# Filler matmuls that keep the TensorE clock up around the last expert of layer 1

A Trainium2 kernel in raw Bass, reviewed for correctness before it was run.

## The reference

~~~python
import jax
import jax.numpy as jnp
from jax import lax
import numpy as np
D_MODEL = 1024
BATCH = 1
SEQ = 256
DEPTH = 2
CTX_LEN = 256
GRID_W = 64
EPS = 1e-6
MLA_HEADS = 4
MLA_Q_RANK = 256
MLA_KV_RANK = 128
MLA_NOPE = 64
MLA_ROPE = 32
MLA_V = 64
ROPE_BASE = 10000.0
Q_BLOCK = 128
NA_HEADS = 4
NA_DIM = 64
NA_KR = 8
NA_KC = 16
ML_HEADS = 4
ML_QK = 64
ML_V = 128
ML_CHUNK = 128
N_EXPERTS = 16
D_EXPERT = 1024
EC_FACTOR = 2
MLA_W = MLA_HEADS * MLA_V
NA_W = NA_HEADS * NA_DIM
ML_W = ML_HEADS * ML_V
IN_SIZES = (MLA_Q_RANK, MLA_KV_RANK, MLA_ROPE,
            NA_W, NA_W, NA_W,
            ML_HEADS * ML_QK, ML_HEADS * ML_QK, ML_W, ML_W, 4 * ML_HEADS,
            3 * D_MODEL)
D_IN = sum(IN_SIZES)
kernel_name = 'hybrid_mla_natten_mlstm_ecmoe_diffusion'
def rmsnorm(x, g):
    xf = x.astype(jnp.float32)
    xf = xf * lax.rsqrt(jnp.mean(jnp.square(xf), axis=-1, keepdims=True) + EPS)
    return (xf * g.astype(jnp.float32)).astype(x.dtype)
def split_in(z):
    offs = np.cumsum(IN_SIZES)[:-1].tolist()
    return jnp.split(z, offs, axis=-1)
def rope_2d(n):
    t = jnp.arange(n)
    pos = jnp.stack([t // GRID_W, t % GRID_W], axis=-1).astype(jnp.float32)
    nf = MLA_ROPE // 4
    inv = ROPE_BASE ** (-jnp.arange(nf, dtype=jnp.float32) / nf)
    ang = pos[..., None] * inv
    return jnp.cos(ang), jnp.sin(ang)
def apply_rope_2d(x, cos, sin):
    xs = x.reshape(x.shape[:-1] + (2, 2, MLA_ROPE // 4))
    x1, x2 = xs[..., 0, :], xs[..., 1, :]
    cos, sin = cos.astype(x.dtype), sin.astype(x.dtype)
    out = jnp.stack([x1 * cos - x2 * sin, x1 * sin + x2 * cos], axis=-2)
    return out.reshape(x.shape)
def mla_queries(cq, g_q, w_uq, cos, sin):
    q = jnp.einsum('bnr,rhe->bnhe', rmsnorm(cq, g_q), w_uq)
    q_nope, q_rope = q[..., :MLA_NOPE], q[..., MLA_NOPE:]
    if cos is not None:
        q_rope = apply_rope_2d(q_rope, cos[:, None], sin[:, None])
    return jnp.concatenate([q_nope, q_rope], axis=-1)
def mla_keys_values(ckv, kr, g_kv, w_ukv, cos, sin):
    kv = jnp.einsum('bnr,rhe->bnhe', rmsnorm(ckv, g_kv), w_ukv)
    k_nope, v = kv[..., :MLA_NOPE], kv[..., MLA_NOPE:]
    if cos is not None:
        kr = apply_rope_2d(kr, cos, sin)
    k_rope = jnp.broadcast_to(kr[:, :, None, :], k_nope.shape[:3] + (MLA_ROPE,))
    return jnp.concatenate([k_nope, k_rope], axis=-1), v
def block_attention(q, k, v):
    B, n, H, E = q.shape
    scale = E ** -0.5
    qb = jnp.moveaxis(q.reshape(B, n // Q_BLOCK, Q_BLOCK, H, E), 1, 0)
    def one_block(q_blk):
        s = jnp.einsum('bqhe,bkhe->bhqk', q_blk, k).astype(jnp.float32) * scale
        p = jax.nn.softmax(s, axis=-1).astype(v.dtype)
        return jnp.einsum('bhqk,bkhv->bqhv', p, v)
    o = lax.map(one_block, qb)
    return jnp.moveaxis(o, 0, 1).reshape(B, n, H, v.shape[-1])
def neighbourhood_attention(q, k, v, k_ctx, v_ctx, rpb):
    B, n, H, d = q.shape
    rows = n // GRID_W
    kr = min(NA_KR, rows)
    scale = d ** -0.5
    grid = lambda t: t.reshape(B, rows, GRID_W, H, d)
    qg, kg, vg = grid(q), grid(k), grid(v)
    cols = jnp.arange(GRID_W)
    col_idx = jnp.clip(cols - NA_KC // 2, 0, GRID_W - NA_KC)[:, None] + jnp.arange(NA_KC)[None, :]
    dc = col_idx - cols[:, None]
    n_loc = kr * NA_KC
    def one_row(r):
        rs = jnp.clip(r - kr // 2, 0, rows - kr)
        q_r = lax.dynamic_index_in_dim(qg, r, axis=1, keepdims=False)
        k_win = lax.dynamic_slice_in_dim(kg, rs, kr, axis=1)[:, :, col_idx]
        v_win = lax.dynamic_slice_in_dim(vg, rs, kr, axis=1)[:, :, col_idx]
        dr = rs + jnp.arange(kr) - r
        bias = rpb[:, dr[:, None, None] + NA_KR - 1, dc[None] + NA_KC - 1]
        bias = jnp.transpose(bias, (0, 2, 1, 3)).reshape(H, GRID_W, n_loc).astype(jnp.float32)
        s_loc = jnp.einsum('bwhd,biwjhd->bhwij', q_r, k_win).reshape(B, H, GRID_W, n_loc)
        s_ctx = jnp.einsum('bwhd,bchd->bhwc', q_r, k_ctx)
        s = jnp.concatenate([s_loc.astype(jnp.float32) * scale + bias,
                             s_ctx.astype(jnp.float32) * scale], axis=-1)
        p = jax.nn.softmax(s, axis=-1).astype(v.dtype)
        p_loc = p[..., :n_loc].reshape(B, H, GRID_W, kr, NA_KC)
        return (jnp.einsum('bhwij,biwjhd->bwhd', p_loc, v_win)
                + jnp.einsum('bhwc,bchd->bwhd', p[..., n_loc:], v_ctx))
    o = lax.map(one_row, jnp.arange(rows))
    return jnp.moveaxis(o, 0, 1).reshape(B, n, H, d)
def mlstm_scan(q, k, v, i_pre, f_pre, state, with_out):
    B, H, n, _ = q.shape
    nc = n // ML_CHUNK
    chunks = lambda t: jnp.moveaxis(t.reshape((B, H, nc, ML_CHUNK) + t.shape[3:]), 2, 0)
    tri = jnp.tril(jnp.ones((ML_CHUNK, ML_CHUNK), dtype=bool))
    def step(carry, inp):
        C, nv, m = carry
        qc, kc, vc, ic, fc = inp
        b = jnp.cumsum(jax.nn.log_sigmoid(fc), axis=-1)
        bL = b[..., -1]
        w_log = bL[..., None] - b + ic
        m_new = jnp.maximum(bL + m, jnp.max(w_log, axis=-1))
        decay = jnp.exp(bL + m - m_new)
        w = jnp.exp(w_log - m_new[..., None])
        C_new = decay[..., None, None] * C + jnp.einsum('bhs,bhsv,bhsk->bhvk', w, vc, kc)
        n_new = decay[..., None] * nv + jnp.einsum('bhs,bhsk->bhk', w, kc)
        new = (C_new, n_new, m_new)
        if not with_out:
            return new, None
        d_log = jnp.where(tri, b[..., :, None] - b[..., None, :] + ic[..., None, :], -jnp.inf)
        inter = b + m[..., None]
        m_t = jnp.maximum(inter, jnp.max(d_log, axis=-1))
        a = jnp.exp(inter - m_t)
        s = jnp.einsum('bhtk,bhsk->bhts', qc, kc) * jnp.exp(d_log - m_t[..., None])
        num = a[..., None] * jnp.einsum('bhvk,bhtk->bhtv', C, qc) + jnp.einsum('bhts,bhsv->bhtv', s, vc)
        den = a * jnp.einsum('bhk,bhtk->bht', nv, qc) + jnp.sum(s, axis=-1)
        h = num / jnp.maximum(jnp.abs(den), jnp.exp(-m_t))[..., None]
        return new, h
    state, hs = lax.scan(step, state, (chunks(q), chunks(k), chunks(v), chunks(i_pre), chunks(f_pre)))
    if not with_out:
        return state, None
    return state, jnp.moveaxis(hs, 0, 2).reshape(B, H, n, ML_V)
def mlstm_bidir(mq, mk, mv, mg, mq_c, mk_c, mv_c, mg_c, b_ml, ctx_out):
    def prep(q, k, v, g):
        B, n, _ = q.shape
        th = lambda t, dd: jnp.transpose(t.reshape(B, n, ML_HEADS, dd), (0, 2, 1, 3)).astype(jnp.float32)
        gates = jnp.transpose((g + b_ml).astype(jnp.float32).reshape(B, n, 4, ML_HEADS), (2, 0, 3, 1))
        return th(q, ML_QK), th(k, ML_QK) * (ML_QK ** -0.5), th(v, ML_V), gates
    q, k, v, g = prep(mq, mk, mv, mg)
    qc, kc, vc, gc = prep(mq_c, mk_c, mv_c, mg_c)
    B = q.shape[0]
    zero = (jnp.zeros((B, ML_HEADS, ML_V, ML_QK), jnp.float32),
            jnp.zeros((B, ML_HEADS, ML_QK), jnp.float32),
            jnp.zeros((B, ML_HEADS), jnp.float32))
    fl = lambda t: jnp.flip(t, axis=2)
    s_f, hc_f = mlstm_scan(qc, kc, vc, gc[0], gc[1], zero, ctx_out)
    _, h_f = mlstm_scan(q, k, v, g[0], g[1], s_f, True)
    s_b, hc_b = mlstm_scan(fl(qc), fl(kc), fl(vc), fl(gc[2]), fl(gc[3]), zero, ctx_out)
    _, h_b = mlstm_scan(fl(q), fl(k), fl(v), fl(g[2]), fl(g[3]), s_b, True)
    h = jnp.transpose(h_f + fl(h_b), (0, 2, 1, 3))
    if not ctx_out:
        return h, None
    return h, jnp.transpose(hc_f + fl(hc_b), (0, 2, 1, 3))
def mlstm_output(h, o, g_ml):
    hn = rmsnorm(h, g_ml.reshape(ML_HEADS, ML_V)).reshape(o.shape[:2] + (ML_W,))
    return hn.astype(o.dtype) * jax.nn.sigmoid(o)
def merge(a, b, m, gates, w_br_mla, w_br_na, w_br_ml, w_out):
    g_a, g_b, g_m = jnp.split(jax.nn.sigmoid(gates), 3, axis=-1)
    flat = lambda t: t.reshape(t.shape[:2] + (-1,))
    y = g_a * (flat(a) @ w_br_mla) + g_b * (flat(b) @ w_br_na) + g_m * (m @ w_br_ml)
    return y @ w_out
def token_mixers(h, hc, w_in, g_q, g_kv, w_uq, w_ukv, rpb, b_ml, g_ml,
                 w_br_mla, w_br_na, w_br_ml, w_out, ctx_out):
    n = h.shape[1]
    (cq, ckv, kr, nq, nk, nv, mq, mk, mv, mo, mg, bg) = split_in(h @ w_in)
    (cq_c, ckv_c, kr_c, nq_c, nk_c, nv_c, mq_c, mk_c, mv_c, mo_c, mg_c, bg_c) = split_in(hc @ w_in)
    cos, sin = rope_2d(n)
    k_c, v_c = mla_keys_values(ckv_c, kr_c, g_kv, w_ukv, None, None)
    k_l, v_l = mla_keys_values(ckv, kr, g_kv, w_ukv, cos, sin)
    a = block_attention(mla_queries(cq, g_q, w_uq, cos, sin),
                        jnp.concatenate([k_c, k_l], axis=1), jnp.concatenate([v_c, v_l], axis=1))
    nh = lambda t: t.reshape(t.shape[:2] + (NA_HEADS, NA_DIM))
    b = neighbourhood_attention(nh(nq), nh(nk), nh(nv), nh(nk_c), nh(nv_c), rpb)
    m, m_c = mlstm_bidir(mq, mk, mv, mg, mq_c, mk_c, mv_c, mg_c, b_ml, ctx_out)
    y = merge(a, b, mlstm_output(m, mo, g_ml), bg, w_br_mla, w_br_na, w_br_ml, w_out)
    if not ctx_out:
        return y, None
    a_c = block_attention(mla_queries(cq_c, g_q, w_uq, None, None), k_c, v_c)
    b_c = block_attention(nh(nq_c), nh(nk_c), nh(nv_c))
    y_c = merge(a_c, b_c, mlstm_output(m_c, mo_c, g_ml), bg_c, w_br_mla, w_br_na, w_br_ml, w_out)
    return y, y_c
def expert_choice_ffn(h, w_router, w1, w3, w2):
    B, n, _ = h.shape
    cap = EC_FACTOR * n // N_EXPERTS
    aff = jax.nn.softmax((h @ w_router).astype(jnp.float32), axis=-1)
    g, idx = lax.top_k(jnp.swapaxes(aff, 1, 2), cap)
    bidx = jnp.arange(B)[:, None, None]
    xs = h[bidx, idx]
    hid = jax.nn.silu(jnp.einsum('becd,edf->becf', xs, w1)) * jnp.einsum('becd,edf->becf', xs, w3)
    y = jnp.einsum('becf,efd->becd', hid, w2) * g[..., None].astype(h.dtype)
    return jnp.zeros_like(h).at[bidx, idx].add(y)
def setup_inputs(seed: int = 0) -> dict:
    key = jax.random.key(seed)
    ks = iter(jax.random.split(key, 32))
    nrm = lambda shape, scale: jax.random.normal(next(ks), shape, jnp.float32) * scale
    L, D = DEPTH, D_MODEL
    f_bias = jnp.linspace(3.0, 6.0, ML_HEADS)
    gate_base = jnp.concatenate([jnp.zeros(ML_HEADS), f_bias, jnp.zeros(ML_HEADS), f_bias])
    return {
        'x': nrm((BATCH, SEQ, D), 1.0),
        'c': nrm((BATCH, D), 1.0),
        'ctx': nrm((BATCH, CTX_LEN, D), 1.0),
        'c_ctx': nrm((D,), 1.0),
        'w_mod': nrm((L, D, 6 * D), 0.5 * D ** -0.5),
        'b_mod': nrm((L, 6 * D), 0.02),
        'g_pre1': 1.0 + nrm((L, D), 0.02),
        'g_post1': 1.0 + nrm((L, D), 0.02),
        'g_pre2': 1.0 + nrm((L, D), 0.02),
        'g_post2': 1.0 + nrm((L, D), 0.02),
        'w_in': nrm((L, D, D_IN), D ** -0.5),
        'g_q': 1.0 + nrm((L, MLA_Q_RANK), 0.02),
        'g_kv': 1.0 + nrm((L, MLA_KV_RANK), 0.02),
        'w_uq': nrm((L, MLA_Q_RANK, MLA_HEADS, MLA_NOPE + MLA_ROPE), MLA_Q_RANK ** -0.5),
        'w_ukv': nrm((L, MLA_KV_RANK, MLA_HEADS, MLA_NOPE + MLA_V), MLA_KV_RANK ** -0.5),
        'rpb': nrm((L, NA_HEADS, 2 * NA_KR - 1, 2 * NA_KC - 1), 0.1),
        'b_ml_gates': gate_base + nrm((L, 4 * ML_HEADS), 0.1),
        'g_ml': 1.0 + nrm((L, ML_W), 0.02),
        'w_br_mla': nrm((L, MLA_W, D), MLA_W ** -0.5),
        'w_br_na': nrm((L, NA_W, D), NA_W ** -0.5),
        'w_br_ml': nrm((L, ML_W, D), ML_W ** -0.5),
        'w_out': nrm((L, D, D), D ** -0.5),
        'w_router': nrm((L, D, N_EXPERTS), D ** -0.5),
        'w_e1': nrm((L, N_EXPERTS, D, D_EXPERT), D ** -0.5),
        'w_e3': nrm((L, N_EXPERTS, D, D_EXPERT), D ** -0.5),
        'w_e2': nrm((L, N_EXPERTS, D_EXPERT, D), D_EXPERT ** -0.5),
    }
def reference(x, c, ctx, c_ctx, w_mod, b_mod, g_pre1, g_post1, g_pre2, g_post2, w_in, g_q, g_kv,
              w_uq, w_ukv, rpb, b_ml_gates, g_ml, w_br_mla, w_br_na, w_br_ml, w_out,
              w_router, w_e1, w_e3, w_e2):
    xc = ctx
    for l in range(DEPTH):
        ctx_out = l < DEPTH - 1
        mod = jax.nn.silu(c) @ w_mod[l] + b_mod[l]
        mod_c = jax.nn.silu(c_ctx) @ w_mod[l] + b_mod[l]
        sh1, sc1, gt1, sh2, sc2, gt2 = jnp.split(mod[:, None, :], 6, axis=-1)
        shc1, scc1, gtc1, shc2, scc2, gtc2 = jnp.split(mod_c, 6, axis=-1)
        h = rmsnorm(x, g_pre1[l]) * (1.0 + sc1) + sh1
        hc = rmsnorm(xc, g_pre1[l]) * (1.0 + scc1) + shc1
        y, y_c = token_mixers(h, hc, w_in[l], g_q[l], g_kv[l], w_uq[l], w_ukv[l], rpb[l],
                              b_ml_gates[l], g_ml[l], w_br_mla[l], w_br_na[l], w_br_ml[l],
                              w_out[l], ctx_out)
        x = x + gt1 * rmsnorm(y, g_post1[l])
        h2 = rmsnorm(x, g_pre2[l]) * (1.0 + sc2) + sh2
        x = x + gt2 * rmsnorm(expert_choice_ffn(h2, w_router[l], w_e1[l], w_e3[l], w_e2[l]), g_post2[l])
        if ctx_out:
            xc = xc + gtc1 * rmsnorm(y_c, g_post1[l])
            hc2 = rmsnorm(xc, g_pre2[l]) * (1.0 + scc2) + shc2
            xc = xc + gtc2 * rmsnorm(expert_choice_ffn(hc2, w_router[l], w_e1[l], w_e3[l], w_e2[l]), g_post2[l])
    return x
_drawn_inputs = setup_inputs
def setup_inputs(seed=0):
    import zlib
    import numpy as np
    out = dict(_drawn_inputs(seed))
    spreads = {}
    factors = {'g_post2': 3.091, 'g_q': 7.716, 'g_kv': 2.715, 'rpb': 5.281}
    for name, (base, spread) in spreads.items():
        noise = np.random.default_rng([zlib.crc32(name.encode()), seed]).standard_normal(out[name].shape)
        drawn = base * np.exp(spread * noise) if base else spread * noise
        out[name] = jnp.asarray(drawn.astype(out[name].dtype))
    for name, factor in factors.items():
        out[name] = (out[name] * factor).astype(out[name].dtype)
    return out
~~~

## The kernel before

This version passed the check below.

Parts that the change does not touch are left out, as marked.

~~~python
from contextlib import ExitStack
import numpy as np
import concourse.bass as bass
from concourse import mybir
F32 = mybir.dt.float32
ALU = mybir.AluOpType
ACT = mybir.ActivationFunctionType
AX = mybir.AxisListType
P = 128
D = 1024
KD = D // P
CTX = 256
SEQ = 256
T = CTX + SEQ
EPS = 1e-6
NEG = -1e30
GRID_W = 64
HEADS = 4
Q_RANK = 256
NOPE = 64
ROPE = 32
QK = NOPE + ROPE
NA_KR, NA_KC = 8, 16
RPB_R, RPB_C = 2 * NA_KR - 1, 2 * NA_KC - 1
ML_V = 128
N_EXP = 16
CAP = 32
GROUP = P // CAP
SLOTS = 7
SLOT = 2048
BLK = SLOT // KD
C_CQ, C_CKV, C_NQ, C_NK, C_NV = 0, 256, 416, 672, 928
C_MQ, C_MK, C_MV, C_MO, C_MG, C_BG = 1184, 1440, 1696, 2208, 2720, 2736
MOD_GROUPS = [(l, g) for l in range(2) for g in range(3)]
# ... lines 35 to 43 left out
class Layer:
    def __init__(self, n):
# ... lines 46 to 56 left out
        self.NT = P // self.M
        self.NW = D // self.NT
UNITS0, PAIRS0 = 32, 8
LAYER0 = dict(
# ... lines 61 to 75 left out
SUMMED = [{2: 6, 3: 15}, {5: 6}]
FIRST_SUMMED = [(0, 1), (2,), (3,), (4, 5), (6, 7), (), ()]
# ... lines 78 to 104 left out
PROJECTIONS = ["gate_parts", "mq0", "gate_rows", "mq1", "mk0", "mk1", *(f"mv{h}{t}" for h in range(2) for t in range(4)),
      "nq0", "nq1", "nk0", "nk1", *(f"nv{t}" for t in range(4)), "ckv", "kr_parts", "cq0", "cq1", "kr", "ckv_sum", "cq_sum",
      "mo0", "mo1", *(f"q{h}" for h in range(HEADS)), "k0", "k1", *(f"v{t}" for t in range(4)), "mo2", "mo3"]
PROJECTION_BANK, BANK_USED_BY = [], []
# ... lines 109 to 124 left out
GROUPS = N_EXP // GROUP
EXPERT_LOADS = []
# ... lines 127 to 131 left out
BASE = []
# ... lines 133 to 136 left out
SPARE = [{14: "yg", 17: "xst1", 20: "ya0", 23: "ya1", 56: "mix0", 72: "mix1", 88: "mix2", 104: "mix3", 120: "held", 136: "mixer_consts"},
         {2: "ctx_rows", 5: "mixer_consts", 8: "old_rows", 11: "ya0", 14: "mix0", 17: "yg", 20: "mix1", 23: "mix2",
          26: "mix3", 29: "merged_end", 32: "ya1", 35: "gains", 38: "held"}]
SPARE_ORDER = [[120, 56, 72, 88, 104, 20, 136], [23, 14, 17], [2, 5, 38, 8, 11], [14, 20, 23, 26], [29, 32, 17, 35]]
SLOT_OF, PREVIOUS, USE = [], [], []
# ... lines 142 to 155 left out
EARLY_ORDER = ("P1", "P2", "P6", "P5", "P7", "P3", "P4")
LATE_ORDER = ("P1", "P2", "P5", "P6", "P3", "P4", "P7")
EARLY, BLOCKS = 3, 12
L_TOKENS = (T, SEQ)
# ... lines 160 to 197 left out
def backbone(nc, x, c, ctx, c_ctx, w_mod, b_mod, g_pre1, g_post1, g_pre2, g_post2, w_in, g_q, g_kv, w_uq, w_ukv,
             rpb, b_ml_gates, g_ml, w_br_mla, w_br_na, w_br_ml, w_out, w_router, w_e1, w_e3, w_e2, rope, out):
    with ExitStack() as stack:
        def sb(name, *shape):
            return stack.enter_context(nc.sbuf_tensor(name, [P, *shape], F32))
        sems = {}
        def sem(name):
            if name not in sems:
                sems[name] = stack.enter_context(nc.semaphore(name))
            return sems[name]
        layers = [Layer(0), Layer(1)]
        X = sb("X", 4, D)
# ... lines 210 to 213 left out
        def gate_row(l, g):
            return rows[:, 2 - 2 * l + (g - 1 if l == 0 else 2 - g), :]
        ident = sb("ident", P)
        ones = sb("ones", P)
        mixer_consts = sb("mixer_consts", 2176)
# ... lines 219 to 238 left out
        ARENA = 23568
# ... lines 240 to 261 left out
        E = [view(14352 + 2048 * b, 4, T) for b in range(2)]
# ... lines 263 to 283 left out
        BT = view(8192, HEADS, 6, GRID_W)
        Pa = [view(14352 + 512 * b, T) for b in range(2)]
        PT = [view(15376 + 512 * b, T) for b in range(2)]
# ... lines 287 to 309 left out
        GT = view(22400, 2, SEQ)
# ... lines 311 to 334 left out
        ps = stack.enter_context(nc.psum_tensor("ps", [P, 8, 512], F32))
        COL_C, COL_GQ, COL_GKV, COL_GML = 0, 16, 20, 22
# ... lines 337 to 349 left out
        maxima = nc.dram_tensor("maxima", [2, 2 * HEADS, T], F32)
# ... lines 351 to 455 left out
        def _(pool):
# ... lines 457 to 513 left out
            own(pool.memset(g_row[:, :], 1.0))
            own(pool.memset(ident[:, :], 0.0))
            pool.affine_select(out=ident[:, :], in_=ident[:, :], compare_op=ALU.not_equal, fill=1.0, base=0,
                               pattern=[[-1, P]], channel_multiplier=1).then_inc(sem("ident_ready"), 1)
            pool.memset(ones[:, :], 1.0)
# ... lines 519 to 521 left out
            own(pool.memset(one_add[0:64, 2:3], 1.0))
            own(pool.tensor_copy(sum4[:, :], ident[:, 0:ROPE]))
            for j in range(1, 4):
                own(pool.tensor_tensor(sum4[:, :], sum4[:, :], ident[:, 32 * j:32 * j + ROPE], ALU.add))
            straight, turned = (a[:, :].rearrange("p (a b i) -> p a b i", a=2, b=2) for a in (sum4, sum4_turned))
            for b in range(2):
# ... lines 528 to 536 left out
            own(pool.iota(iota[:, :], pattern=[[1, CAP]], base=0, channel_multiplier=0,
                          allow_small_or_imprecise_dtypes=True))
            pool.nop().then_inc(sem("consts_ready"), 1)
            mod_rows_load(0)
# ... lines 541 to 698 left out
        def _(pe):
# ... lines 700 to 705 left out
            def transpose(o, i, n):
                return pe.transpose(o, i, ident[0:n, 0:n])
            def keep_busy(n, cols):
                for _ in range(n):
                    pe.matmul(ps[:, 1, 0:cols], ident[:, :], X[:, 3, 0:cols], start=True, stop=True)
            def keep_clock(n, b):
                for _ in range(n):
                    pe.matmul(ps[:, b, 0:P], ident[:, :], ident[:, :], start=True, stop=True)
            def mod_product(o, k):
                w = next_slot()
                for j in range(4):
                    mm = pe.matmul(ps[32 * j:32 * j + 32, 6, :], cT[:, k, :], w[:, 512 * j:512 * j + 512],
                                   start=k == 0, stop=k == KD - 1, skip_group_check=True)
                mm.then_inc(used, 1)
            def mods_done(l, u):
# ... lines 721 to 726 left out
            def mod_sum(o, acc):
# ... lines 728 to 730 left out
                for s in streams:
                    for j in range(4):
                        mm = pe.matmul(ps[32 * j:32 * j + 32, 6, :], pick[:, s, :], acc[s][:, 512 * j:512 * j + 512],
                                       start=s == streams[0], stop=s == 1, skip_group_check=True)
                mm.then_inc(sem("mod_summed"), 1)
            def merge_mods(l, u):
# ... lines 737 to 791 left out
            for l, L in enumerate(layers):
# ... lines 793 to 804 left out
                else:
                    for t in range(4):
                        pe.wait_ge(sem("diag_ready"), t + 1)
                        for k in range(KD):
                            mm = pe.matmul(ps[:, post_bank(t) + k // 4, k % 4 * P:(k % 4 + 1) * P], X[:, t, k * P:(k + 1) * P],
                                           diag[:, t, :], start=True, stop=True)
                            if k % 4 == 3:
                                mm.then_inc(sem("h1_tr"), 1)
# ... lines 813 to 824 left out
                def parts_of(name, stationary):
# ... lines 826 to 830 left out
                    for k in range(KD):
                        b = k % 4
                        mm = pe.matmul(ps[32 * b:32 * b + 32, PROJECTION_BANK[i], :], stationary(k), hT[:, k, :],
                                       start=k < 4, stop=k >= 4, skip_group_check=True)
                    mm.then_inc(sem("proj_ready"), 1)
                w = blk(next_slot())
# ... lines 837 to 843 left out
                project(l, "gate_rows", lambda b: b[:, :], [(gate_sum.rearrange("p f d h -> p (f d h)"), gate_parts)])
                feature_major(l, "mq1", w, 1, tq, True)
                if l == 0:
                    first_mods(0)
# ... lines 848 to 867 left out
                def pair_scores_ml(h):
                    if h:
                        pe.wait_ge(sem("p_ready"), before("p_ready", l) + 2 * h)
                    for s in range(4):
                        for i in range(2):
                            mm = pe.matmul(ps[:, 2 * i + s // 2, 256 * (s % 2):256 * (s % 2) + 256],
                                           mk[64 * i:64 * i + 64, h // 2, s * P:(s + 1) * P], mq[64 * i:64 * i + 64, h // 2, tq],
                                           start=True, stop=True)
                            if s == 3:
                                mm.then_inc(sem("sc_ready"), 1)
                def scores_ml(h):
# ... lines 879 to 884 left out
                    if h % 2 == 0:
                        for s in range(2):
                            for i in range(2):
                                pe.matmul(ps[:, 3 * i + s, :], mk[64 * i:64 * i + 64, h // 2, s * P:(s + 1) * P],
                                          mq[64 * i:64 * i + 64, h // 2, :], start=True, stop=True)
                    p0 = 64 * (h % 2)
                    for s in range(2, 4):
                        mm = pe.matmul(ps[:, 2, 256 * (s - 2):256 * (s - 2) + 256], mk[p0:p0 + 64, h // 2, s * P:(s + 1) * P],
                                       mq[p0:p0 + 64, h // 2, CTX:T], start=True, stop=True)
                    mm.then_inc(sem("sc_ready"), 1)
                def values_ml(u):
# ... lines 896 to 930 left out
                parts_of("kr_parts", lambda k: w[:, k, P:P + ROPE])
                slot_done[0] = True
                w_cq = blk(next_slot())
                for j in range(2):
# ... lines 935 to 942 left out
                pe.wait_ge(sem("proj_taken"), BANK_USED_BY[i] + 1)
                pe.matmul(ps[64:96, PROJECTION_BANK[i], :], sum4[:, :], kr_parts, start=True, stop=True).then_inc(used, 1)
                slot_done[0] = False
                pe.matmul(ps[96:128, PROJECTION_BANK[i], 0:SEQ], sum4_turned[:, :], kr_parts[:, CTX:T], start=True, stop=True)\
                    .then_inc(sem("proj_ready"), 1)
                pe.wait_ge(sem("proj_taken"), pj_index(l, "ckv") + 1)
# ... lines 949 to 980 left out
                def score(i):
# ... lines 982 to 988 left out
                    else:
                        a, b = nq[p0:p0 + 64, h // 2, t * P:(t + 1) * P], nk[p0:p0 + 64, h // 2, 0:nkey]
                    pe.matmul(ps[:, i % 2, 0:nkey], a, b, start=True, stop=True).then_inc(sem("attn_score"), 1)
                def turn(i):
                    kind, h, t = L.units[i]
# ... lines 994 to 1012 left out
                def gate_matmul(n, p, k, w):
# ... lines 1014 to 1017 left out
                    A, B, C = (ps[:, b, 0:L_TOKENS[l] // 2] for b in product_banks(n))
# ... lines 1019 to 1054 left out
                    mm = pe.matmul(o, wt[:, k, :], at[:, k, :], start=name in first and k == 0, stop=k == 3,
                                   skip_group_check=True)
                    if k == 3:
                        mm.then_inc(sem("products"), 1)
# ... lines 1059 to 1126 left out
                def spread_gate(which):
                    row = gate_row(l, which)
                    for si, s in enumerate(L.streams):
                        for half in range(2):
# ... lines 1131 to 1133 left out
                            r = 32 * ((2 if which == 2 else 0) + half) + s
                            pe.matmul(ps[:, gate_bank(which, g), :], ident[:, r:r + 1].to_broadcast([P, P]), row,
                                      start=True, stop=True).then_inc(sem(f"g{which}_ready"), 1)
                pe.wait_ge(sem("merged"), before("merged", l) + KD)
                wo = [blk(next_slot()) for nb in range(D // BLK)]
                o = 0
                for t in L.chunks:
                    for nb in range(D // BLK):
                        if t == L.chunks[-1] and nb == 2:
                            pe.wait_ge(sem("router_scaled"), l + 1)
                            pe.wait_ge(sem("g1_taken"), before("g1_taken", l) + 2 * L.ns)
                            for si, s in enumerate(L.streams):
                                mm = pe.matmul(ps[:, 6, si * P:(si + 1) * P], ones[:, :], wsh[:, s, :, :].rearrange("p k e -> p (k e)"),
                                               start=True, stop=True)
                            mm.then_inc(sem("shift_ready"), 1)
                        if o >= 6:
# ... lines 1150 to 1184 left out
                def logit_parts(js):
                    pe.wait_ge(sem("xt_act"), before("xt_act", l) + js[-1] + 1)
                    pe.wait_ge(sem("xt_dve"), before("xt_dve", l) + js[-1] + 1)
                    for j in js:
                        t = L.chunks[j]
                        for r in range(2):
                            for b in range(4):
                                mm = pe.matmul(ps[32 * b:32 * b + 32, parts_bank(L, j), t * P:(t + 1) * P], wrs[:, t // 2, 4 * r + b, :],
                                               XTs[l][:, t, 4 * r + b, :], start=r == 0, stop=r == 1, skip_group_check=True)
                    mm.then_inc(sem("logit_parts"), 1)
                def logit_sums(js):
                    pe.wait_ge(sem("lgT_ready"), before("lgT_ready", l) + (2 if js[-1] == L.nt - 1 else 1))
                    for j in js:
                        t = L.chunks[j]
                        at = (t % 2 * L.ns + L.streams.index(t // 2)) * N_EXP
                        mm = pe.matmul(ps[:, parts_bank(L, j) + 1, at:at + N_EXP], lgT[:, t * P:(t + 1) * P], sum4[:, 0:N_EXP],
                                       start=True, stop=True)
                    mm.then_inc(sem("logits"), 1)
                for j in range(L.nt):
                    turn_rows(j)
                    if l and j == 0:
                        pe.wait_ge(sem("shift_taken"), l + 1)
                        keep_clock(5, 7)
                pe.wait_ge(sem("wo_taken"), before("wo_taken", l) + o)
                firsts, last = list(range(L.nt - 1)), [L.nt - 1]
                logit_parts(firsts)
                logit_parts(last)
                logit_sums(firsts)
                logit_sums(last)
                if l:
                    keep_clock(5, 7)
                else:
                    pe.wait_ge(sem("mod_part"), 4 * KD)
                    pe.wait_ge(sem("mod_row"), 4)
                    for j in range(4):
                        mm = pe.matmul(ps[32 * j:32 * j + 32, 6, :], pick[:, 1, :], mod4_acc[j], start=True, stop=True)
                    mm.then_inc(sem("mod_summed"), 1)
                R = N_EXP * L.ns
                pe.wait_ge(sem("aff_ready"), before("aff_ready", l) + 1)
                for c2 in range(2):
                    mm = transpose(ps[0:R, 2, c2 * P:(c2 + 1) * P],
                                   aff[:, c2 * L.ns:(c2 + 1) * L.ns, :].rearrange("p s e -> p (s e)"), P)
                mm.then_inc(sem("affT_tr"), 1)
                keep_busy(6, 512)
                pe.wait_ge(sem("rank_ready"), before("rank_ready", l) + 1)
                for c2 in range(2):
                    mm = transpose(ps[:, 3, 32 * c2:32 * c2 + R], csum[0:R, c2 * P:(c2 + 1) * P], R)
                mm.then_inc(sem("rank_tr"), 1)
                keep_busy(3, 256)
                M, NT, NW = L.M, L.NT, L.NW
                nb, NB_ = NW // P, 4 * L.ns
                def gather(g, pieces):
                    pe.wait_ge(sem("rows_scaled"), before("rows_scaled", l) + 2 * L.ns * (g + 1))
                    if g >= 2:
                        pe.wait_ge(sem("ya_added"), before("ya_added", l) + 1 + NB_ * (g - 1))
                    for b, si in pieces:
                        s = L.streams[si]
                        if l == 0 and g == 0 and s:
                            pe.wait_ge(sem("mod_row"), 5)
                        for i in range(4):
                            k = 4 * b + i
                            for c2 in range(2):
                                mm = pe.matmul(ps[:, 4 + 2 * s + b, i * P:(i + 1) * P], X[:, 2 * s + c2, paired(k)],
                                               Srs[l][:, si, c2, :], start=c2 == 0, stop=c2 == 1)
                        mm.then_inc(sem("gathered"), 1)
                def turn_gates(g):
                    pe.wait_ge(sem("weighted"), before("weighted", l) + g + 1)
                    if g == GROUPS - 1:
                        pe.wait_ge(sem("g2_taken"), before("g2_taken", l) + 2 * L.ns)
                    last = 2 * min(g + 2, GROUPS)
                    pe.wait_ge(sem("xs_lat"), before("xs_lat", l) + last)
                    if L.ns == 2:
                        pe.wait_ge(sem("xs_ctx"), before("xs_ctx", l) + last)
                    for si in range(L.ns):
                        for c2 in range(2):
                            mm = transpose(ps[:, 4, (2 * si + c2) * P:(2 * si + c2 + 1) * P],
                                           Sgs[l][:, si, c2, :], P)
                    mm.then_inc(sem("gt_tr"), 1)
                def scatter(g):
                    pe.wait_ge(sem("y_taken"), before("y_taken", l) + (g + 1) * GROUP)
                    pe.wait_ge(sem("gt_ready"), before("gt_ready", l) + g + 1)
                    pe.wait_ge(sem("ya_added"), before("ya_added", l) + 1 + NB_ * g)
                    for o in range(NB_):
                        si, c2, half = o // 4, (o // 2) % 2, o % 2
                        if o >= 4:
                            pe.wait_ge(sem("ya_added"), before("ya_added", l) + NB_ * g + (o - 4 + 2))
                        pe.matmul(ps[:, 4 + o % 4, :], GT[:, si, c2 * P:(c2 + 1) * P], Yg[:, si, half * 512:(half + 1) * 512],
                                  start=True, stop=True).then_inc(sem("scattered"), 1)
                def sums_into_banks(os):
                    for o in os:
                        si, c2, half = o // 4, (o // 2) % 2, o % 2
                        mm = pe.matmul(ps[:, final_bank(L, o), :], ident[:, :],
                                       Ya[:, 2 * L.streams[si] + c2, half * 512:(half + 1) * 512],
                                       start=True, stop=False, skip_group_check=True)
                def last_scatter():
                    pe.wait_ge(sem("y_taken"), before("y_taken", l) + N_EXP)
                    pe.wait_ge(sem("y_half"), l + 1)
                    for o in range(NB_):
                        si, c2, half = o // 4, (o // 2) % 2, o % 2
                        if o == 7:
                            sums_into_banks((7,))
                        pe.matmul(ps[:, final_bank(L, o), :], GT[:, si, c2 * P:(c2 + 1) * P], Yg[:, si, half * 512:(half + 1) * 512],
                                  start=False, stop=True, skip_group_check=True).then_inc(sem("scattered"), 1)
                def expert_in(e, m):
                    for q in range(4):
                        if e % GROUP == 0 and m == 0:
                            x_at = 2 * (e // GROUP) + q // 2 + 1
                            pe.wait_ge(sem("xs_lat"), before("xs_lat", l) + x_at)
                            if L.ns == 2:
                                pe.wait_ge(sem("xs_ctx"), before("xs_ctx", l) + x_at)
                        w = next_slot().rearrange("p (k n) -> p k n", k=2)
                        if q == 0 and e:
                            if m == 0:
                                pe.wait_ge(sem("silu"), before("silu", l) + e)
                            else:
                                pe.wait_ge(sem("hid_ready"), before("hid_ready", l) + e)
                        for k in range(2):
                            kk = 2 * q + k
                            for j in range(NT):
                                mm = pe.matmul(ps[M * j:M * j + M, m, 0:NW], XSTs[l][e // GROUP % 2][:, kk, e % GROUP, 0:M],
                                               w[:, k, j * NW:(j + 1) * NW], start=kk == 0, stop=kk == KD - 1)
                        mm.then_inc(used, 1)
                def turn_units(e):
                    pe.wait_ge(sem("hid_ready"), before("hid_ready", l) + e + 1)
                    for b in range(nb):
                        mm = transpose(ps[:, 2, b * P:(b + 1) * P], hids[l][:, paired(b)], P)
                    mm.then_inc(sem("hid_tr"), 1)
                def expert_out(e):
                    if e == N_EXP - 1 and L.ns == 2:
                        sums_into_banks((4, 5))
                    pe.wait_ge(sem("hidT_ready"), before("hidT_ready", l) + e + 1)
                    if e == N_EXP - 1 and L.ns == 2:
                        sums_into_banks((6,))
                    if e:
                        pe.wait_ge(sem("y_taken"), before("y_taken", l) + e)
                    for q in range(4):
                        w = next_slot().rearrange("p (k n) -> p k n", k=2)
                        for k in range(2):
                            kk = 2 * q + k
                            lhs = hidTs[l][:, (kk % nb) * P + (kk // nb) * M:(kk % nb) * P + (kk // nb) * M + M]
                            for j in range(NT):
                                mm = pe.matmul(ps[M * j:M * j + M, 3, 0:NW], lhs,
                                               w[:, k, j * NW:(j + 1) * NW], start=kk == 0, stop=kk == KD - 1)
                        mm.then_inc(used, 1)
                        if e == N_EXP - 2:
                            sums_into_banks((q,))
                        if e == N_EXP - 1 and l == 1 and q < 3:
                            keep_busy(1, 512)
                gather(0, gather_pieces(L, 0))
                for e in range(N_EXP + 1):
                    if e < N_EXP:
                        expert_in(e, 0)
                    if e:
                        turn_units(e - 1)
                    g, at = divmod(e, GROUP)
                    if e == N_EXP - 2:
                        pe.wait_ge(sem("ya_added"), before("ya_added", l) + 1 + NB_ * (GROUPS - 1))
                        spread_gate(2)
                    if at == 1 and g:
                        if l == 0 and g == 1:
                            pe.wait_ge(sem("mod_col"), 5)
                        scatter(g - 1)
                    pieces = gather_pieces(L, g + 1)
                    if at == 2 and g + 1 < GROUPS:
                        gather(g + 1, pieces[1:2])
                    if at == 3:
                        turn_gates(g)
                        if l == 0 and g == 0:
                            mod_turn(4)
                    if e < N_EXP:
                        expert_in(e, 1)
                    if e == N_EXP - 1:
                        pe.wait_ge(sem("gt_ready"), before("gt_ready", l) + GROUPS)
                        pe.wait_ge(sem("g2_taken"), before("g2_taken", l) + 2 * L.ns)
                        pe.wait_ge(sem("ya_added"), before("ya_added", l) + 1 + NB_ * (GROUPS - 1))
                    if at == 2 and g + 1 < GROUPS and L.ns == 2:
                        gather(g + 1, pieces[2:3])
                    if e:
                        expert_out(e - 1)
                    if at == 1 and g + 1 < GROUPS:
                        gather(g + 1, pieces[0:1])
                    if at == 2 and g + 1 < GROUPS and L.ns == 2:
                        gather(g + 1, pieces[3:4])
                last_scatter()
        @block.scalar
        def _(act):
            done = [0]
            def own(ins):
                done[0] += 1
                ins.then_inc(sem("act_own"), 1)
                act.wait_ge(sem("act_own"), done[0])
            def copy(o, i):
                return act.activation(o, i, ACT.Copy)
            def rstd(o, i, n):
                own(act.activation(o, i, ACT.Ln, bias=eps_t[:, 0:1], scale=1.0 / n))
                return act.activation(o, o, ACT.Exp, scale=-0.5)
            def exp_ln():
                act.preload_act_table_set("natural_log_exp_and_others")
            def mod_cols(o):
                l, g = MOD_GROUPS[o]
                act.wait_ge(sem("mod_tr"), o + 1)
                src = ps[:, 7, :].rearrange("p (b j r) -> p b j r", b=4, r=32)[:, :, :, 0:2]
                copy(modT[:, l, g, :, :, :], src).then_inc(sem("mod_col"), 1)
            def norm_stat(which, t, junk):
                own(act.activation(junk, X[:, t, :], ACT.Square, accum_out=stat[:, t:t + 1]))
                rstd(stat[:, t:t + 1], stat[:, t:t + 1], D).then_inc(sem(f"n{which}_rstd"), 1)
            def h1_bank(t, b):
                act.wait_ge(sem("h1_tr"), 2 * t + b + 1)
                s_ = t // 2
                for i in range(4):
                    k = 4 * b + i
                    ins = act.activation(hT[:, k, t * P:(t + 1) * P], ps[:, post_bank(t) + b, i * P:(i + 1) * P], ACT.Identity,
                                         bias=mod_col(1, SH1, k, s_), scale=mod_col(1, SC1, k, s_))
                ins.then_inc(sem("h1_act"), 1)
            pj = [0]
            def bank(l, name):
                i = pj_index(l, name)
                assert i == pj[0]
                pj[0] += 1
                act.wait_ge(sem("proj_ready"), i + 1)
                return ps[:, PROJECTION_BANK[i], :]
            def took(ins):
                ins.then_inc(sem("proj_taken"), 1)
            def took_plain(o, i, func=ACT.Copy, scale=1.0):
                took(act.activation(o, i, func, scale=scale))
            act.wait_ge(small, 16 * 6)
            act.activation(vrow[0:16, :], vrow[0:16, :], ACT.Silu).then_inc(sem("vrow_ready"), 1)
            act.wait_ge(sem("vrow_tr"), 1)
            act.wait_ge(sem("consts_ready"), 1)
            own(copy(vcol[:, 0:30], ps[:, 7, 0:30]))
            for s, at in ((1, 0), (0, 8)):
                ins = copy(cT[:, :, s:s + 1], vcol[:, at:at + 8].rearrange("p (k a) -> p k a", a=1))
            ins.then_inc(sem("vcol_ready"), 1)
            exp_ln()
            for l, L in enumerate(layers):
                tq, nt = L.tq, L.nt
                if l == 0:
                    act.wait_ge(sem("x_loaded"), 32)
                    for t in range(4):
                        norm_stat(1, t, junk1)
                    for k in range(KD):
                        act.wait_ge(sem("n1_tr"), k + 1)
                        copy(hT[:, k, 0:CTX], ps[:, k % 2, 0:CTX]).then_inc(sem("raw_ctx"), 1)
                    mod_cols(0)
                    act.wait_ge(sem("mod_col"), 1)
                    act.wait_ge(sem("raw_ctx"), KD)
                    for k in range(KD):
                        v = hT[:, k, 0:CTX]
                        act.activation(v, v, ACT.Identity, bias=mod_col(0, SH1, k, 0), scale=mod_col(0, SC1, k, 0))\
                            .then_inc(sem("n1_ctx"), 1)
                else:
                    for t in range(1, 4):
                        h1_bank(t, 1)
                if l == 0:
                    took_plain(mq[:, 0, tq], bank(l, "mq0")[:, tq])
                    took_plain(gate_parts, bank(l, "gate_parts"))
                else:
                    took_plain(gate_parts, bank(l, "gate_parts"))
                    took_plain(mq[:, 0, tq], bank(l, "mq0")[:, tq])
                act.wait_ge(sem("bml_loaded"), 128)
                b = bank(l, "gate_rows")
                for p0, row in ((0, rI), (64, rF)):
                    act.activation(row[p0:p0 + 32, :], b[p0:p0 + 32, :], ACT.Identity, bias=bml[p0:p0 + 32, l:l + 1])
                    ins = act.activation(row[p0 + 32:p0 + 64, :].rearrange("p (s t) -> p s t", s=2)[:, :, ::-1],
                                         b[p0 + 32:p0 + 64, :].rearrange("p (s t) -> p s t", s=2), ACT.Identity,
                                         bias=bml[p0 + 32:p0 + 64, l:l + 1])
                took(ins)
                act.wait_ge(sem("abs_f"), before("abs_f", l) + 1)
                own(act.activation(rA[64:128, :], rA[64:128, :], ACT.Exp, scale=-1.0))
                act.activation(rA[64:128, :], rA[64:128, :], ACT.Ln, bias=1.0).then_inc(sem("log1p"), 1)
                took_plain(mq[:, 1, tq], bank(l, "mq1")[:, tq])
                for c2 in range(2):
                    took_plain(mk[:, c2, :], bank(l, f"mk{c2}"), scale=0.125)
                act.wait_ge(sem("rows_tr"), before("rows_tr", l) + 1)
                copy(gcol, ps[:, 4, 0:256].rearrange("p (t r) -> p t r", t=4))
                act.activation(enm, ps[:, 4, 256:512].rearrange("p (t r) -> p t r", t=4), ACT.Exp, scale=-1.0)\
                    .then_inc(sem("cols_ready"), 1)
                for half in range(2):
                    for t in range(4):
                        took_plain(mv1[:, t, 2 * half:2 * half + 2, 0:ML_V],
                                   bank(l, f"mv{half}{t}")[:, 0:256].rearrange("p (h v) -> p h v", h=2))
                for u in range(len(L.pairs)):
                    d = L.pairs[u][1]
# ... lines 1468 to 1529 left out
                def part_copy(n, name, g0, g1):
                    if name in ("P2", "P7", "P3"):
                        return
                    A, B, C = (ps[:, b, 0:L_TOKENS[l] // 2] for b in product_banks(n))
# ... lines 1534 to 1624 left out
                NW = L.NW
# ... lines 1626 to 1648 left out
                for e in range(N_EXP + 1):
                    if e < N_EXP:
                        act.wait_ge(used, expert_load(l, e, 0, 3) + 1)
                        if e:
                            act.wait_ge(sem("hid_ready"), before("hid_ready", l) + e)
                        act.activation(sghs[l][:, 0:NW], ps[:, 0, 0:NW], ACT.Silu).then_inc(sem("silu"), 1)
                    if e:
                        act.wait_ge(sem("hid_tr"), before("hid_tr", l) + e)
                        copy(hidTs[l][:, 0:NW], ps[:, 2, 0:NW]).then_inc(sem("hidT_ready"), 1)
                    if e == N_EXP:
                        act.wait_ge(used, expert_load(l, N_EXP - 1, 2, 3) + 1)
                        for j in range(2, 4):
                            si, at = y_piece(L, j)
                            ins = copy(Yg[3 * CAP:4 * CAP, si, at:at + NW], ps[j * CAP:(j + 1) * CAP, 3, 0:NW])
                        ins.then_inc(sem("y_half"), 1)
                    g, at = divmod(e, GROUP)
# ... lines 1665 to 1701 left out
        def _(dve):
# ... lines 1703 to 1751 left out
            def diagonal(t):
                dve.wait_ge(sem("n1_rstd"), before("n1_rstd", 1) + t + 1)
                dve.tensor_scalar(diag[:, t, :], ident[:, :], stat[:, t:t + 1], None, ALU.mult).then_inc(sem("diag_ready"), 1)
            def h1_bank(t, b):
                dve.wait_ge(sem("h1_tr"), 2 * t + b + 1)
# ... lines 1757 to 1763 left out
            for l, L in enumerate(layers):
# ... lines 1765 to 1917 left out
                def row_max(i):
# ... lines 1919 to 1921 left out
                    if kind == "na" and t >= 2:
# ... lines 1923 to 1925 left out
                        own(dve.tensor_tensor(loc, loc, BT[:, h, d0:d0 + 4, :].rearrange("p d c -> p (d c)"), ALU.add))
                    dve.tensor_reduce(stat[:, 32 + i % 2:33 + i % 2], ps[:, i % 2, 0:n_], AX.X, ALU.max, negate=True)\
                        .then_inc(sem("attn_max"), 1)
                def normalise(i):
# ... lines 1930 to 1942 left out
                def gate_add(n, quarter, g0, g1):
                    A, B, C = (ps[:, b, 0:L_TOKENS[l] // 2] for b in product_banks(n))
# ... lines 1945 to 2046 left out
                R = N_EXP * ns
# ... lines 2048 to 2069 left out
                def per_token(at):
                    return stat[:, at:at + 2 * ns].rearrange("p (a e) -> p a e", e=1).to_broadcast([P, 2 * ns, N_EXP])
                own(dve.tensor_reduce(stat[:, 52:52 + 2 * ns], lgs, AX.X, ALU.max, negate=True))
                dve.tensor_tensor(lgs, lgs, per_token(52), ALU.add).then_inc(sem("lg_shift"), 1)
                dve.wait_ge(sem("lg_exp"), before("lg_exp", l) + 1)
# ... lines 2075 to 2105 left out
                NW, NB_ = L.NW, 4 * ns
# ... lines 2107 to 2123 left out
                for e in range(N_EXP + 1):
# ... lines 2125 to 2131 left out
                    if e < N_EXP:
                        dve.wait_ge(sem("silu"), before("silu", l) + e + 1)
                        dve.wait_ge(used, expert_load(l, e, 1, 3) + 1)
                        dve.tensor_tensor(hids[l][:, 0:NW], sghs[l][:, 0:NW], ps[:, 1, 0:NW], ALU.mult)\
                            .then_inc(sem("hid_ready"), 1)
                    if e:
                        ee = (e - 1) % GROUP
                        dve.wait_ge(used, expert_load(l, e - 1, 2, 3) + 1)
                        for j in range(4 if e < N_EXP else 2):
                            si, at = y_piece(L, j)
                            ins = dve.tensor_copy(Yg[ee * CAP:(ee + 1) * CAP, si, at:at + NW],
                                                  ps[j * CAP:(j + 1) * CAP, 3, 0:NW])
                        ins.then_inc(sem("y_taken"), 1)
                def scaled(j):
# ... lines 2146 to 2209 left out
def y_piece(L, j):
    return (j % 2, (j // 2) * L.NW) if L.ns == 2 else (0, j * L.NW)
_INS = ['x', 'c', 'ctx', 'c_ctx', 'w_mod', 'b_mod', 'g_pre1', 'g_post1', 'g_pre2', 'g_post2', 'w_in', 'g_q', 'g_kv',
        'w_uq', 'w_ukv', 'rpb', 'b_ml_gates', 'g_ml', 'w_br_mla', 'w_br_na', 'w_br_ml', 'w_out',
        'w_router', 'w_e1', 'w_e3', 'w_e2']
def kernel(**inputs):
# ... lines 2216 to 2221 left out
    for name in _INS:
        a = _np.ascontiguousarray(inputs[name])
        arrays[f"in_{name}_dram"] = a
        args.append(nc.dram_tensor(f"in_{name}_dram", a.shape, _mybir.dt.from_np(a.dtype), kind="ExternalInput").ap())
    a = rope_table()
    arrays["rope_dram"] = a
    args.append(nc.dram_tensor("rope_dram", a.shape, _mybir.dt.from_np(a.dtype), kind="ExternalInput").ap())
    args.append(nc.dram_tensor("out_0_dram", (1, SEQ, D), _mybir.dt.from_np(_np.dtype("float32")), kind="ExternalOutput").ap())
# ... lines 2230 to 2233 left out
~~~

## The change

The change keeps the PE array active through the last expert of the second layer, where it would otherwise idle on weight loads and on the hidden-unit hand-off. After each weight slot of `expert_in`, four identity matmuls go to columns `NW:NW+P` of the bank in use, which layer 1 leaves free. Four more go to bank 1 through `keep_clock(4, 1)` before the last `expert_out`. They replace the three `keep_busy(1, 512)` calls that stood between the slots of that `expert_out`.

~~~diff
--- before.py
+++ after.py
@@ -1303,8 +1303,11 @@
                             for j in range(NT):
                                 mm = pe.matmul(ps[M * j:M * j + M, m, 0:NW], XSTs[l][e // GROUP % 2][:, kk, e % GROUP, 0:M],
                                                w[:, k, j * NW:(j + 1) * NW], start=kk == 0, stop=kk == KD - 1)
                         mm.then_inc(used, 1)
+                        if e == N_EXP - 1 and l:
+                            for _ in range(4):
+                                pe.matmul(ps[:, m, NW:NW + P], ident[:, :], ident[:, :], start=True, stop=True, skip_group_check=True)
                 def turn_units(e):
                     pe.wait_ge(sem("hid_ready"), before("hid_ready", l) + e + 1)
                     for b in range(nb):
                         mm = transpose(ps[:, 2, b * P:(b + 1) * P], hids[l][:, paired(b)], P)
@@ -1327,10 +1330,8 @@
                                                w[:, k, j * NW:(j + 1) * NW], start=kk == 0, stop=kk == KD - 1)
                         mm.then_inc(used, 1)
                         if e == N_EXP - 2:
                             sums_into_banks((q,))
-                        if e == N_EXP - 1 and l == 1 and q < 3:
-                            keep_busy(1, 512)
                 gather(0, gather_pieces(L, 0))
                 for e in range(N_EXP + 1):
                     if e < N_EXP:
                         expert_in(e, 0)
@@ -1358,8 +1359,10 @@
                         pe.wait_ge(sem("g2_taken"), before("g2_taken", l) + 2 * L.ns)
                         pe.wait_ge(sem("ya_added"), before("ya_added", l) + 1 + NB_ * (GROUPS - 1))
                     if at == 2 and g + 1 < GROUPS and L.ns == 2:
                         gather(g + 1, pieces[2:3])
+                    if e == N_EXP and l:
+                        keep_clock(4, 1)
                     if e:
                         expert_out(e - 1)
                     if at == 1 and g + 1 < GROUPS:
                         gather(g + 1, pieces[0:1])
~~~

## The check

The check is the build for the chip, then a run in the instruction-level simulator with its race detector on. The run must end, and the outputs must be finite and agree with the reference within bounds. The ways it can end:

A. it passes
B. a data race: two accesses to the same memory (SBUF, PSUM or DRAM) that nothing orders, a PSUM bank conflict among them
C. a semaphore race: a wait that different increments can meet, or an increment or clear that is not ordered with a wait and can change what the wait sees
D. deadlock or hang: instructions wait on each other for ever, whether the build finds the cycle, the simulator stops, or the run times out
E. NaN or inf turns up in an output or on the way
F. wrong values: finite, but they differ from the reference by more than the check allows
G. a read of memory that was never written or still holds another tile's data, or an access out of bounds
H. the build refuses the kernel: no space, an operand or instruction that the hardware rules do not allow, or a check of the builder such as low-precision accumulation
I. the chip stops the program with an error

## The review, before the run

**Shapes.** In layer 1 `ns` is 1, and `y_piece` returns `(0, j * L.NW)` for four pieces covering D = 1024. So NW = 256, NT = 4 and M = 32. The filler writes columns 256:384 of bank `m`, on all 128 partitions. That is inside the bank and is a legal fp32 operand. `ident` has been ready since the start of the kernel.

**Banks 0 and 1 against their readers (least trust).** The fillers come after `mm.then_inc(used, 1)`, and for q = 3 that increment is what releases the reader.
- For m = 0, ScalarE passes `act.wait_ge(used, expert_load(l, e, 0, 3) + 1)` and runs `act.activation(sghs[l][:, 0:NW], ps[:, 0, 0:NW], ACT.Silu)`.
- Its other wait, `hid_ready` for expert 14, should be met by then. Expert 14's second product ended before `expert_out(13)`, four weight slots earlier.
- TensorE is meanwhile issuing four matmuls into bank 0, columns 256:384. No semaphore separates them from the Silu read.
- For m = 1, VectorE reads `ps[:, 1, 0:NW]` after `expert_load(l, e, 1, 3) + 1`, with four fillers into bank 1 equally unordered.

The columns are disjoint, but bank and quadrants are the same. The Trainium skill's page "PSUM — Partial Sum Buffer" says that a TensorE write and a ScalarE or VectorE read of one bank and quadrant collide even at disjoint columns. The older code avoided this: its fillers in bank 1 ran after `turn_units(15)` had waited for `hid_ready`.

**Accumulation in the same bank.** The expert's group spans eight kk steps with `start=kk == 0, stop=kk == KD - 1`. After q = 0, 1 and 2 the group is still open, and the filler uses `start=True` on all four quadrants of that bank. The same skill page says this clears the written-bits of the whole 2 KiB bank over those quadrants, not only the columns written.
- The next matmul (kk = 2, 4, 6) has `start=False`, finds its bits clear, and overwrites.
- The final value holds only kk = 6 and 7, a quarter of the contraction, for both products of expert 15.
- `skip_group_check=True` only silences the check; it does not protect the bits.
- The result is finite. Up to 32 of 256 tokens would get a wrong expert term, then normalised and scaled by `g_post2`. That should exceed any sensible bound if the run reaches the comparison.

**Read after the last clear.** The q = 3 fillers clear the bits but leave the data, so the readers find written values. `gather` already restarts groups inside a bank before it is read.

**`keep_clock(4, 1)` at e = 16.** It follows `turn_units(15)`, which waits for expert 15's `hid_ready`, so VectorE has finished with bank 1. The removed `keep_busy` wrote bank 1 after the layer 1 sums were placed, so bank 1 is not a final-sum bank there. Safe.

**Semaphores.** No filler increments anything, and the removed calls incremented nothing. `used` still gets one increment per slot, and no wait value changes. No deadlock and no semaphore race.

**Weight slots.** Fillers read only `ident`, so the early `used` release cannot expose a weight buffer that is still being read.

**Layer 0.** The guards `and l` skip it. Its NW of 512 would have put the filler outside the bank.

There are two real faults. The bank collision appears while expert 15 runs, when the race detector can stop the program. The lost partial sums appear only at the output comparison. If the detector compares byte ranges alone, the failure becomes wrong values.

Chances: A 5%, B 55%, C 1%, D 1%, E 1%, F 33%, G 1%, H 2%, I 1%.

Forecast: B.

## The result

The version failed with a data race.

~~~text
PsumBankConflict: PSUM bank conflict (core 0): Activation READ(ps) and the earlier PE WRITE(ps) both use PSUM bank 0, partitions 0-31, and nothing orders them: the earlier instruction is PE instruction #4960 and engine Activation is only synchronized with PE instructions through #4956. Two engines may not access one 2048-byte PSUM bank within the same 32-partition quadrant at the same time, reads included and whether or not their bytes overlap (here partitions 0-127 on PE and 0-127 on Activation): the bank is one single-ported RAM per partition and the hardware does not arbitrate. On trn2 the NEFF runs to completion and NRT reports TRAINIUM_NC_ERROR_TYPE_PSUM_COLLISION (NRT_EXEC_COMPLETED_WITH_ERR, code 1004), a colliding read can return corrupted data and a colliding Activation or DVE write is mostly dropped; measured for every pairing of a PE write, an Activation read or write and a DVE read or write in one block, clean across quadrants and across banks. Order the two with a semaphore wait, or put them on different banks. (neuron-cc's scheduler fences such pairs, in a pass concourse does not run; Tile serializes the accesses to each PSUM bank.)
Prior Instruction I-8270 :  PE Matmult out=[dt.float32@ps_set+256:[[4096, 128], [1, 128]]] in=[dt.float32@ident_set:[[128, 128], [1, 128]], dt.float32@ident_set:[[128, 128], [1, 128]]] start_tensor_calc=True stop_tensor_calc=True tile_size=(128, 128) tile_position=(0, 0) 
Current Instruction I-9986 : ACT Activation wait:S[hid_ready]>=31 out=[dt.float32@arena_set+18432:[[23568, 128], [1, 256]]] in=[dt.float32@ps_set:[[4096, 128], [1, 256]], 0, 1, 0] func=ActivationFunctionType.Silu  update:S[silu]++1
~~~

## The repair

A later version passed the same check. Against the failing version:

~~~diff
--- before.py
+++ after.py
@@ -1298,21 +1298,22 @@
                                 pe.wait_ge(sem("silu"), before("silu", l) + e)
                             else:
                                 pe.wait_ge(sem("hid_ready"), before("hid_ready", l) + e)
                         for k in range(2):
                             kk = 2 * q + k
                             for j in range(NT):
                                 mm = pe.matmul(ps[M * j:M * j + M, m, 0:NW], XSTs[l][e // GROUP % 2][:, kk, e % GROUP, 0:M],
                                                w[:, k, j * NW:(j + 1) * NW], start=kk == 0, stop=kk == KD - 1)
                         mm.then_inc(used, 1)
-                        if e == N_EXP - 1 and l:
-                            for _ in range(4):
-                                pe.matmul(ps[:, m, NW:NW + P], ident[:, :], ident[:, :], start=True, stop=True, skip_group_check=True)
+                        if e == N_EXP - 1 and l and q < 3:
+                            name = ("hid_ready", "hidT_ready")[m]
+                            pe.wait_ge(sem(name), before(name, l) + e)
+                            keep_clock(4, 1 + m)
                 def turn_units(e):
                     pe.wait_ge(sem("hid_ready"), before("hid_ready", l) + e + 1)
                     for b in range(nb):
                         mm = transpose(ps[:, 2, b * P:(b + 1) * P], hids[l][:, paired(b)], P)
                     mm.then_inc(sem("hid_tr"), 1)
                 def expert_out(e):
                     if e == N_EXP - 1 and L.ns == 2:
                         sums_into_banks((4, 5))
                     pe.wait_ge(sem("hidT_ready"), before("hidT_ready", l) + e + 1)
~~~

## Why

**The fault.** In `expert_in`, the fillers of q = 3 stand after the increment that releases the bank's reader:

- `mm.then_inc(used, 1)`
- `pe.matmul(ps[:, m, NW:NW + P], ident[:, :], ident[:, :], start=True, stop=True, skip_group_check=True)`, four times.

They write bank `m`, the bank that the engine just released will read.

**How the message arises.**
- In layer 1, NW is 256. The reported write `ps_set+256`, 128 columns wide, is `ps[:, 0, 256:384]`, so m is 0.
- The ScalarE instruction carries `hid_ready>=31`. Layer 0 gives 16 increments, one per expert, and `before("hid_ready", l) + e` with e = 15 makes 31. It is the Silu of the last expert of layer 1.
- That Silu also follows `act.wait_ge(used, expert_load(l, e, 0, 3) + 1)`, met by the last real matmul of q = 3. The fillers increment nothing.
- The tool puts ScalarE's knowledge of TensorE at #4956 and the conflicting write at #4960. The difference of four fits the last product matmul followed by four fillers, with the last filler reported.
- Columns 0:256 and 256:384 are disjoint, but bank and quadrants are the same, and the rule counts those.

With m = 1, the fillers after q = 3 stand in the same relation to VectorE's read of `ps[:, 1, 0:NW]`. The run names only the first conflict, so that one is read from the code (not run).

**A second fault, not reported.** The fillers after q = 0, 1 and 2 use `start=True` in the bank of an open group. By the written-bits rule, the next product matmul overwrites, and only kk = 6 and 7 would survive. No output comparison is shown for this version, so the effect is not run.

**The repair.**
- `q < 3` drops the fillers after q = 3. The remaining ones precede the q = 3 products in TensorE's order, so the `used` increment covers them. This alone would end the reported conflict, but with bank `m` kept it would leave the lost sums (not run).
- `keep_clock(4, 1 + m)` moves the fillers to bank 1 during the first product and to bank 2 during the second. This takes them out of the bank being accumulated, and so cures the second fault. It also takes them out of bank 0.
- `pe.wait_ge(sem(name), before(name, l) + e)` makes the new banks free. `hid_ready` 31 means VectorE has read bank 1 for expert 14. `hidT_ready` 31 means ScalarE has copied bank 2 for expert 14. Without these waits, the moved fillers could meet those reads.
- The next readers are ordered too. Expert 15's second product into bank 1 and `turn_units(15)` into bank 2 follow the fillers on TensorE, and their increments release the readers.
- The new waits close no cycle. Expert 14's `hid_ready` needs products issued before `expert_in(15, 0)`. Its `hidT_ready` needs `turn_units(14)` and, since ScalarE runs in order, the Silu of expert 15, which needs the products of `expert_in(15, 0)`; both stand before `expert_in(15, 1)`.

This is a cure, not a silenced check: the order and the banks are changed. The `keep_clock(4, 1)` before the last `expert_out` and the removal of `keep_busy(1, 512)` stay as they were in a version that passes, so they have no part in the failure.

**Not settled.** The bank move and `q < 3` were run only together, so no run shows which would have sufficed. No run shows how large the error from the lost partial sums would be.

## On a chip

Yes, it can do harm: by the Trainium skill's page "PSUM — Partial Sum Buffer", a TensorE write that overlaps in time with a ScalarE or VectorE read of the same bank and quadrant ends the run with status 1004 and can corrupt the read, disjoint columns included. Whether the four fillers really overlap the reads depends on timing that nothing shown measures. The cleared written-bits would lose partial sums whatever the timing, by the same page.

## The review in hindsight

The forecast was right, and so was the cause. The deciding step was to place the fillers after the increment: "for q = 3 that increment is what releases the reader". From there the review named the Silu read of bank 0 against columns 256:384, which is the pair in the tool's message, and did not accept disjoint columns as safe.

It also separated the race from the lost partial sums and judged that the detector would speak first, which the run bears out. Its note that the older fillers followed a wait on `hid_ready` points at the kind of ordering the repair adds.

One small slip: it puts the end of expert 14's second product "four weight slots earlier". Counting to the fillers after q = 3 gives eight, four in `expert_out(13)` and four in `expert_in(15, 0)`. The slip understates the margin and changes nothing.

## What to carry to other kernels

When filler matmuls are added to keep TensorE busy, treat each as a PSUM write: find the semaphore increments before it, and ask which engines they let into the same bank and quadrant while it may still run. Free columns of a bank in use are not free space, because collisions go by bank and quadrant. A `start=True` matmul there also clears the written-bits of an open accumulation group in the quadrants it writes. Of the bank chosen, check that its last reader has been waited for, that its next reader is released by a later matmul, and that it holds no open group and no data still to be read: bank `m` between the slots meets the first two and still loses the sums.
